# A change to a kernel

A Trainium2 kernel in raw Bass. Each change is traced through the code before it is run; then its result is given, and at the end why.

## The inputs

From the reference program:

~~~python
D_MODEL = 1024
BATCH = 1
SEQ = 256
DEPTH = 2
D_MIX = D_MODEL
DIFF_HEADS = 4
DIFF_QK_DIM = D_MIX // 16
DIFF_V_DIM = 2 * DIFF_QK_DIM
RET_HEADS = 4
RET_K_DIM = D_MIX // 16
RET_V_DIM = D_MIX // 8
D_FF = ((8 * D_MODEL // 3 + 255) // 256) * 256
Q_BLOCK = 128
RET_CHUNK = 128
NORM_EPS = 1e-6
HALF_STEP = 0.5
LAMBDA_INIT_STD = 0.1
DIFF_QK_W = DIFF_HEADS * 2 * DIFF_QK_DIM
DIFF_V_W = DIFF_HEADS * DIFF_V_DIM
RET_QK_W = RET_HEADS * RET_K_DIM
RET_V_W = RET_HEADS * RET_V_DIM
IN_COLS = 2 * DIFF_QK_W + DIFF_V_W + 2 * RET_QK_W + 2 * RET_V_W
OUT_ROWS = DIFF_V_W + RET_V_W
kernel_name = 'hymba_diffattn_retention_macaron'
_drawn_inputs = setup_inputs
def setup_inputs(seed: int = 0) -> dict:
    key = jax.random.key(seed)
    ks = jax.random.split(key, 20)
    f32 = jnp.float32
    def normal(k, shape, scale):
        return jax.random.normal(k, shape, f32) * scale
    def gain(k, shape):
        return 1.0 + 0.02 * jax.random.normal(k, shape, f32)
    return {
        'x': normal(ks[0], (BATCH, SEQ, D_MODEL), 1.0),
        'norm_ffn1': gain(ks[1], (DEPTH, D_MODEL)),
        'w1_gate': normal(ks[2], (DEPTH, D_MODEL, D_FF), D_MODEL ** -0.5),
        'w1_up': normal(ks[3], (DEPTH, D_MODEL, D_FF), D_MODEL ** -0.5),
        'w1_down': normal(ks[4], (DEPTH, D_FF, D_MODEL), D_FF ** -0.5),
        'norm_mix': gain(ks[5], (DEPTH, D_MODEL)),
        'w_in': normal(ks[6], (DEPTH, D_MODEL, IN_COLS), D_MODEL ** -0.5),
        'lambda_q1': normal(ks[7], (DEPTH, DIFF_QK_DIM), LAMBDA_INIT_STD),
        'lambda_k1': normal(ks[8], (DEPTH, DIFF_QK_DIM), LAMBDA_INIT_STD),
        'lambda_q2': normal(ks[9], (DEPTH, DIFF_QK_DIM), LAMBDA_INIT_STD),
        'lambda_k2': normal(ks[10], (DEPTH, DIFF_QK_DIM), LAMBDA_INIT_STD),
        'diff_subln': gain(ks[11], (DEPTH, DIFF_V_DIM)),
        'w_out': normal(ks[12], (DEPTH, OUT_ROWS, D_MODEL), OUT_ROWS ** -0.5),
        'norm_ffn2': gain(ks[13], (DEPTH, D_MODEL)),
        'w2_gate': normal(ks[14], (DEPTH, D_MODEL, D_FF), D_MODEL ** -0.5),
        'w2_up': normal(ks[15], (DEPTH, D_MODEL, D_FF), D_MODEL ** -0.5),
        'w2_down': normal(ks[16], (DEPTH, D_FF, D_MODEL), D_FF ** -0.5),
        'norm_final': gain(ks[17], (D_MODEL,)),
    }
def setup_inputs(seed=0):
    import zlib
    import numpy as np
    out = dict(_drawn_inputs(seed))
    spreads = {}
    factors = {'norm_ffn1': 3.58,
     'lambda_q2': 4.459,
     'diff_subln': 13.26,
     'norm_ffn2': 5.569,
     'norm_final': 8.251}
    for name, (base, spread) in spreads.items():
        noise = np.random.default_rng([zlib.crc32(name.encode()), seed]).standard_normal(out[name].shape)
        drawn = base * np.exp(spread * noise) if base else spread * noise
        out[name] = __import__('jax').numpy.asarray(drawn.astype(out[name].dtype))
    for name, factor in factors.items():
        out[name] = (out[name] * factor).astype(out[name].dtype)
    return out
~~~

## The kernel

This version passes the check below. Parts that the changes do not touch are left out, as marked.

~~~python
from contextlib import ExitStack
import numpy as np
import concourse.bass as bass
from concourse import mybir
F32 = mybir.dt.float32
F32R = mybir.dt.float32r
BF16 = mybir.dt.bfloat16
ALU = mybir.AluOpType
ACT = mybir.ActivationFunctionType
P = 128
D, SEQ, DEPTH = 1024, 256, 2
TT = SEQ // P
KT = D // P
F = ((8 * D // 3 + 255) // 256) * 256
CH = 256
STEPS = F // CH
HEADS = 4
QK = D // 16
V = 2 * QK
EPS = 1e-6
MASKED = -3.0e38
SCALE = QK ** -0.5
PIECE = 2048
RAW, SLOTS = 3, 6
AHEAD = 2
FFN_PIECES = 3 * STEPS
PROJ = 6
MIX_PIECES = 2 * (PROJ - 1) + 4 + 4
MIX0 = FFN_PIECES
FFN2 = MIX0 + MIX_PIECES
LP = FFN2 + FFN_PIECES
assert LP % SLOTS == 0 and STEPS % 2 == 1
LOOPED = (STEPS - 3) // 2
W0 = 2 * (PROJ - 1) + 4
SLOPES = [2.0 ** (-8.0 * (h + 1) / HEADS) for h in range(HEADS)]
LOG_DECAY = [float(np.log(1.0 - 2.0 ** (-5.0 - h))) for h in range(HEADS)]
LAM_INIT = [0.8 - 0.6 * float(np.exp(-0.3 * l)) for l in range(DEPTH)]
def build(nc, x_in, norm_ffn1, w1_gate, w1_up, w1_down, norm_mix, w_in, lam_q1, lam_k1, lam_q2, lam_k2,
          subln, w_out, norm_ffn2, w2_gate, w2_up, w2_down, norm_final, out):
    ctx = ExitStack()
    with ctx:
        def sb(name, shape, dt=F32):
            return ctx.enter_context(nc.sbuf_tensor(name, shape, dt))
        def sem(name):
            return ctx.enter_context(nc.semaphore(name))
# ... lines 46 to 52 left out
        aT_hi = sb("aT_hi", [P, 4, SEQ], F32R)
        aT_lo = sb("aT_lo", [P, 4, SEQ], F32R)
# ... lines 55 to 57 left out
        hidden = hid[:, 512:1024].rearrange("p (t n) -> p t n", t=TT)
# ... lines 59 to 62 left out
        qT = sb("qT", [P, HEADS, SEQ])
        kT = sb("kT", [P, HEADS, SEQ])
        rT = sb("rT", [P, 4, SEQ])
        bias8 = sb("bias8", [P, HEADS, SEQ])
        decay = sb("decay", [P, HEADS, SEQ])
        ident = sb("ident", [P, P])
        lams = qT[:, 0:2, :].rearrange("p a (b n) -> p (a b) n", b=2)
        gsub2 = sb("gsub2", [P, DEPTH, V])
        gsub = sb("gsub", [P, V])
        st = sb("st", [P, 64])
        ssq, rstd, tmp = st[:, 0:2], st[:, 2:4], st[:, 4:8]
        neg_half = st[:, 8:12]
        lam_dot, lam_exp, neg_init, neg_lam = st[:, 12:16], st[:, 16:20], st[:, 20:22], st[:, 22:23]
# ... lines 76 to 80 left out
        def z(h, c, a, b):
            o = ((h % 2) * 2 + c) * 384
            return wide[:, :, :].rearrange("p t n -> p (t n)")[:, o + a:o + b]
        def probsT(h, a, b):
            t = (qT, kT)[h % 2]
            return t[:, 2 * (h // 2):2 * (h // 2) + 2, :].rearrange("p a n -> p (a n)")[:, a:b]
        def retT(h, a, b):
            t = hid[:, :] if h < 2 else rqk[:, :, :].rearrange("p t n -> p (t n)")
            return t[:, (h % 2) * 384 + a:(h % 2) * 384 + b]
        acc = [ctx.enter_context(nc.psum_tensor(f"acc{i}", [P, 512], F32)) for i in range(4)]
        gu = [ctx.enter_context(nc.psum_tensor(f"gu{i}", [P, 512], F32)) for i in range(2)]
        tp = [ctx.enter_context(nc.psum_tensor(f"tp{i}", [P, 512], F32)) for i in range(2)]
# ... lines 93 to 99 left out
        slot_free = sem("slot_free")
        acc_ready, x_new, xg_ready, sq_done, rstd_done, xT_psum, xT_hi_done, xT_lo_done = (
            sem(n) for n in ("acc_ready", "x_new", "xg_ready", "sq_done", "rstd_done", "xT_psum", "xT_hi_done", "xT_lo_done"))
        rstd_tmp, normed = sem("rstd_tmp"), sem("normed")
        gu_ready, silu_done, hidden_done, hT_psum, hT_hi_done, hT_lo_done = (
            sem(n) for n in ("gu_ready", "silu_done", "hidden_done", "hT_psum", "hT_hi_done", "hT_lo_done"))
        proj_ready, proj_read = sem("proj_ready"), sem("proj_read")
        qkT_psum, qkT_done = sem("qkT_psum"), sem("qkT_done")
        scores_ready, max_done, negmax_done, exp_done, rec_steps, probs_part, probs_done = (
            sem(n) for n in ("scores_ready", "max_done", "negmax_done", "exp_done", "rec_steps", "probs_part", "probs_done"))
        probsT_psum, probsT_done, pv_ready, o_sq_done, o_rstd_done, o_done = (
            sem(n) for n in ("probsT_psum", "probsT_done", "pv_ready", "o_sq_done", "o_rstd_done", "o_done"))
        ret_ready, retT_done, ro_ready, ro_sq_done, ro_rstd_done, ro_done = (
# ... lines 113 to 117 left out
        PHASES = 3
        @block.sync
        def _(sp):
            sp.sem_inc(lo_done, RAW)
            sp.dma_start(x[:, 0, :], x_in[0, 0:P, :]).then_inc(x_loaded[0], 16)
            def load(layer, it, pos, srcs, n=PIECE):
                sp.wait_ge(lo_done, LP * layer + SLOTS * it + pos + 1)
                dst = raw[:, pos % RAW, 0:n]
                for half, src in enumerate(srcs):
                    if len(srcs[0].shape) == 3 and srcs[0].shape[1] == 4:
                        d = dst.rearrange("p (k g n) -> p k g n", k=4, g=2)[:, :, half, :]
                    else:
                        d = dst[:, half * n // 2:(half + 1) * n // 2]
                        if len(src.shape) == 3:
                            d = d.rearrange("p (k n) -> p k n", k=src.shape[1])
                    sp.dma_start(d, src).then_inc(raw_loaded[pos % RAW], 16)
            def ffn(layer, base, wg, wu, wd):
                def load_gu(it, pos, j):
                    for h in range(2):
                        rows = [w[layer, h * 512:(h + 1) * 512, bass.ds(j * CH, CH)].rearrange("(k p) n -> p k n", p=P)
                                for w in (wg, wu)]
                        load(layer, it, base + pos + h, rows)
                def load_down(it, pos, j):
                    load(layer, it, base + pos, [wd[layer, bass.ds(j * CH + k * P, P), :] for k in range(2)])
                load_gu(0, 0, 0)
                load_gu(0, 2, 1)
                load_down(0, 4, 0)
                with sp.Fori(0, LOOPED) as it:
                    for u in range(2):
                        load_gu(it, 5 + 3 * u, 2 * it + 2 + u)
                        load_down(it, 7 + 3 * u, 2 * it + 1 + u)
                e = FFN_PIECES - 4
                load_gu(0, e, STEPS - 1)
                load_down(0, e + 2, STEPS - 2)
                load_down(0, e + 3, STEPS - 1)
# ... lines 153 to 172 left out
        def _(pool):
            def load_gain(src):
                pool.dma_start(gain[:, :], src.partition_broadcast(P)).then_inc(gain_loaded, 16)
            def entry(q, tt):
                pool.wait_ge(sq_done, TT * q + tt + 1)
                nc.gpsimd.tensor_scalar(tmp[:, tt:tt + 1], ssq[:, tt:tt + 1], 1.0 / D, EPS, ALU.mult, ALU.add).then_inc(rstd_tmp, 1)
                pool.wait_ge(rstd_tmp, TT * q + tt + 1)
                nc.gpsimd.tensor_tensor(rstd[:, tt:tt + 1], tmp[:, tt:tt + 1], neg_half[:, 0:1], ALU.pow).then_inc(rstd_done, 1)
            def head_factor(layer, i, when, count, done):
                fs = slice(4 * i, 4 * i + 4)
                pool.wait_ge(when, count)
                nc.gpsimd.tensor_scalar(h_tmp[:, fs], h_ssq[:, fs], 1.0 / V, EPS, ALU.mult, ALU.add).then_inc(head_tmp, 1)
                pool.wait_ge(head_tmp, 4 * layer + i + 1)
                nc.gpsimd.tensor_tensor(h_rstd[:, fs], h_tmp[:, fs], neg_half, ALU.pow).then_inc(done, 1)
            nc.gpsimd.memset(ident[:, :], 0.0).then_inc(pool_steps, 1)
            nc.gpsimd.memset(neg_half, -0.5).then_inc(pool_steps, 1)
            pool.wait_ge(pool_steps, 2)
            nc.gpsimd.affine_select(out=ident[:, :], in_=ident[:, :], compare_op=ALU.not_equal, fill=1.0, base=0,
                                    pattern=[[-1, P]], channel_multiplier=1).then_inc(consts_made, 1)
            nc.gpsimd.iota(decay[:, :, :], pattern=[[0, HEADS], [1, SEQ]], base=0, channel_multiplier=-1,
                           allow_small_or_imprecise_dtypes=True).then_inc(pool_steps, 1)
            for i, lam in enumerate((lam_q1, lam_k1, lam_q2, lam_k2)):
                pool.dma_start(lams[:, i, :], lam.rearrange("l n -> (l n)").partition_broadcast(P)).then_inc(lam_loaded, 16)
            pool.dma_start(gsub2[:, :, :].rearrange("p l n -> p (l n)"),
                           subln.rearrange("l n -> (l n)").partition_broadcast(P)).then_inc(lam_loaded, 16)
            for l in range(DEPTH):
                nc.gpsimd.memset(neg_init[:, l:l + 1], -LAM_INIT[l]).then_inc(pool_steps, 1)
            for tt in range(TT):
                entry(0, tt)
            nc.gpsimd.iota(bias8[:, :, :], pattern=[[0, HEADS], [-1, SEQ]], base=P, channel_multiplier=1,
                           allow_small_or_imprecise_dtypes=True).then_inc(pool_steps, 1)
            pool.wait_ge(pool_steps, 4 + DEPTH)
            for h in range(HEADS):
                nc.gpsimd.tensor_scalar(bias8[:, h, :], bias8[:, h, :], -SLOPES[h] / SCALE, None, ALU.mult).then_inc(pool_steps, 1)
            pool.wait_ge(decay_exp, HEADS)
            nc.gpsimd.tensor_scalar(decay[:, :, :], decay[:, :, :], SCALE, None, ALU.mult).then_inc(pool_steps, 1)
            pool.wait_ge(pool_steps, 5 + HEADS + DEPTH)
            nc.gpsimd.affine_select(out=bias8[:, :, :], in_=bias8[:, :, :], compare_op=ALU.is_ge, fill=MASKED, base=P,
                                    pattern=[[0, HEADS], [-1, SEQ]], channel_multiplier=1).then_inc(consts_made, 1)
            nc.gpsimd.affine_select(out=decay[:, :, :], in_=decay[:, :, :], compare_op=ALU.is_ge, fill=0.0, base=0,
                                    pattern=[[0, HEADS], [1, SEQ]], channel_multiplier=-1).then_inc(consts_made, 1)
            def next_gain(q, src):
                pool.wait_ge(xg_ready, 4 * q + 4)
                load_gain(src)
            def mixer_and_ffn2_entry(layer):
                for tt in range(TT):
                    entry(3 * layer + 1, tt)
                next_gain(3 * layer + 1, norm_ffn2[layer, :])
                for pair in range(2):
                    head_factor(layer, pair, o_sq_done, 2 * layer + pair + 1, o_rstd_done)
                for tt in range(TT):
                    head_factor(layer, 2 + tt, ro_sq_done, 2 * layer + tt + 1, ro_rstd_done)
                for tt in range(TT):
                    entry(3 * layer + 2, tt)
            next_gain(0, norm_mix[0, :])
            mixer_and_ffn2_entry(0)
            if DEPTH > 1:
                with pool.Fori(1, DEPTH) as layer:
                    next_gain(3 * layer - 1, norm_ffn1[layer, :])
                    for tt in range(TT):
                        entry(3 * layer, tt)
                    next_gain(3 * layer, norm_mix[layer, :])
                    mixer_and_ffn2_entry(layer)
            next_gain(3 * DEPTH - 1, norm_final[:])
            for tt in range(TT):
                entry(3 * DEPTH, tt)
        @block.scalar
        def _(act):
            def split_hi(layer, pos, it=0, n=PIECE):
                act.wait_ge(raw_loaded[pos % RAW], 32 * (LP // RAW * layer + 2 * it + pos // RAW + 1))
                act.wait_ge(slot_free, LP * layer + SLOTS * it + pos + 1)
                nc.scalar.activation(w_hi[:, pos % SLOTS, 0:n], raw[:, pos % RAW, 0:n], ACT.Copy).then_inc(hi_done, 1)
            def ahead(layer, pos, some=range(AHEAD)):
                for p_ in some:
                    split_hi(layer, pos + p_)
            def ahead_after(layer, f, some):
                if f == 0:
                    ahead(layer, MIX0, some)
                else:
                    with act.If(layer < DEPTH - 1):
                        ahead(layer, LP, some)
            def squares(q, tt):
                if isinstance(q, int) and q == 0:
                    act.wait_ge(x_loaded[tt], 16)
                else:
                    act.wait_ge(x_new, 4 * (q - 1) + 2 * tt + 2)
                nc.scalar.activation(junk.bitcast(BF16)[:, tt * D:(tt + 1) * D], x[:, tt, :], ACT.Square, accum_out=ssq[:, tt:tt + 1]).then_inc(sq_done, 1)
            def xT_parts(q, tt):
                for half in range(2):
                    act.wait_ge(xT_psum, 4 * q + 2 * tt + half + 1)
                    nc.scalar.activation(xT_hi[:, 4 * half:4 * half + 4, tt * P:(tt + 1) * P],
                                         tp[half][:, :].rearrange("p (k n) -> p k n", k=4), ACT.Copy).then_inc(xT_hi_done, 1)
            def enter(q):
                for tt in range(TT):
                    xT_parts(q, tt)
                    squares(q, tt)
            def ffn(layer, f, base):
                s0 = STEPS * (2 * layer + f)
                def silu(s_, tt, it, pos):
                    if tt == 0:
                        act.wait_ge(gu_ready, s_ + 1)
                    else:
                        act.wait_ge(slot_free, SLOTS + LP * layer + SLOTS * it + base + pos + 1)
                    nc.scalar.activation(silu_g[:, tt, :], gu[tt][:, 0:CH], ACT.Silu, scale=rstd[:, tt:tt + 1]).then_inc(silu_done, 1)
                def hidden_hi(e, par, tt):
                    act.wait_ge(hT_psum, e + 1)
                    nc.scalar.activation(aT_hi[:, 2 * par:2 * par + 2, tt * P:(tt + 1) * P],
                                         tp[tt][:, 0:CH].rearrange("p (k n) -> p k n", k=2), ACT.Copy).then_inc(hT_hi_done, 1)
                def step(s_, par, it, pos, nxt):
                    silu(s_, 0, it, pos)
                    nxt(0)
                    silu(s_, 1, it, pos)
                    hidden_hi(2 * s_, par, 0)
                    nxt(1)
                    hidden_hi(2 * s_ + 1, par, 1)
                    nxt(2)
                def pieces(it, *lots):
                    return lambda i: None if lots[i] is None else split_hi(layer, base + lots[i], it)
                def last_lots(i):
                    if i == 0:
                        split_hi(layer, base + FFN_PIECES - 1)
                        ahead_after(layer, f, [0])
                    elif i == 1:
                        ahead_after(layer, f, [1])
                split_hi(layer, base + 2)
                act.wait_ge(rstd_done, TT * (3 * layer + 2 * f) + TT)
                step(s0, 0, 0, 1, pieces(0, 3, 4, None))
                step(s0 + 1, 1, 0, 3, pieces(0, 5, 6, 7))
                with act.Fori(0, LOOPED) as it:
                    for u in range(2):
                        p_ = 8 + 3 * u
                        step(s0 + 2 * it + 2 + u, u, it, 6 + 3 * u, pieces(it, p_, p_ + 1, p_ + 2))
                step(s0 + STEPS - 1, 0, 0, FFN_PIECES - 3, last_lots)
            def head_squares(n, src, done):
                dst, half = h_ssq[:, 4 * n:4 * n + 4], n % 2
                for i in range(4):
                    ins = nc.scalar.activation(junk[:, (4 * half + i) * P:(4 * half + i + 1) * P], src[:, i * P:(i + 1) * P], ACT.Square, accum_out=dst[:, i:i + 1])
                ins.then_inc(done, 1)
            def mixer(layer):
                def read_proj(c, tt, dst, func=ACT.Copy):
                    if tt == 0:
                        act.wait_ge(proj_ready, PROJ * layer + c + 1)
                    else:
                        act.wait_ge(slot_free, SLOTS + LP * layer + MIX0 + (2 * c + 2 if c < PROJ - 1 else W0))
                    nc.scalar.activation(dst, gu[tt][:, :], func, scale=rstd[:, tt:tt + 1]).then_inc(proj_read, 1)
                def exps(h):
                    act.wait_ge(negmax_done, HEADS * layer + h + 1)
                    for t, (a, b) in enumerate(((0, 256), (256, 384))):
                        for c in range(2):
                            i = (h % 2) * 4 + 2 * t + c
                            ins = nc.scalar.activation(z(h, c, a, b), z(h, c, a, b), ACT.Exp, bias=nmx[:, i:i + 1],
                                                       accum_out=sums[:, i:i + 1])
                    ins.then_inc(exp_done, 1)
                def read_probsT(h):
                    act.wait_ge(probsT_psum, HEADS * layer + h + 1)
                    nc.scalar.activation(probsT(h, 0, 384), tp[h % 2][:, 0:384], ACT.Copy).then_inc(probsT_done, 1)
                def mixed_hi(n, dst, src):
                    act.wait_ge(mT_psum, 4 * layer + n + 1)
                    nc.scalar.activation(dst, src[:, :].rearrange("p (k n) -> p k n", k=4), ACT.Copy).then_inc(mT_hi_done, 1)
                def prep(pos, n=PIECE):
                    split_hi(layer, MIX0 + pos, 0, n)
                act.wait_ge(rstd_done, TT * (3 * layer + 1) + TT)
                prep(2)
                for c, dst in enumerate((dq_dk[:, :, 0:512], dq_dk[:, :, 512:1024], dv[:, :, :])):
                    for tt in range(TT):
                        prep(2 * c + 3 + tt)
                        read_proj(c, tt, dst[:, tt, :])
                act.wait_ge(lam_steps, 2 * DEPTH)
                own = bass.ds(2 * layer, 2)
                nc.scalar.activation(lam_exp[:, own], lam_dot[:, own], ACT.Exp).then_inc(lam_exped, 1)
# ... lines 343 to 352 left out
                prep(13, PIECE // 2)
                act.wait_ge(pv_ready, 2 * layer + 1)
                head_squares(0, gu[1], o_sq_done)
                read_probsT(2)
                read_probsT(3)
                prep(14)
                read_proj(5, 0, gate[:, 0, :], ACT.Silu)
                act.wait_ge(pv_ready, 2 * layer + 2)
                head_squares(1, acc[0], o_sq_done)
                for tt in range(TT):
                    act.wait_ge(o_rstd_done, 2 * layer + tt + 1)
                    act.wait_ge(ro_ready, 2 * layer + tt + 1)
                    head_squares(2 + tt, tp[tt], ro_sq_done)
# ... lines 366 to 396 left out
        def _(dve):
            def split_lo(layer, pos, it=0, n=PIECE):
                dve.wait_ge(hi_done, LP * layer + SLOTS * it + pos + 1)
                nc.vector.tensor_tensor(w_lo[:, pos % SLOTS, 0:n], raw[:, pos % RAW, 0:n],
                                        w_hi[:, pos % SLOTS, 0:n].bitcast(F32), ALU.subtract).then_inc(lo_done, 1)
            def ahead(layer, pos, some=range(AHEAD)):
                for p_ in some:
                    split_lo(layer, pos + p_)
            def ahead_after(layer, f, some):
                if f == 0:
                    ahead(layer, MIX0, some)
                else:
                    with dve.If(layer < DEPTH - 1):
                        ahead(layer, LP, some)
            def lo_of(dst, src, hi, done):
                nc.vector.tensor_tensor(dst, src, hi.bitcast(F32), ALU.subtract).then_inc(done, 1)
            def residual(q, tt, factor, used):
                if factor is None:
                    dve.wait_ge(x_loaded[tt], 16)
                    dve.wait_ge(gain0_loaded, 16)
                else:
                    dve.wait_ge(gain_loaded, 16 * q)
                for half in range(2):
                    cols = slice(half * 512, (half + 1) * 512)
                    if factor is not None:
                        if (tt, half) != (1, 1):
                            dve.wait_ge(acc_ready, 3 * (q - 1) + 2 * tt + half + 1)
                        else:
                            dve.wait_ge(slot_free, SLOTS + used)
                        nc.vector.scalar_tensor_tensor(x[:, tt, cols], acc[2 * tt + half][:, :], factor, x[:, tt, cols],
                                                       ALU.mult, ALU.add).then_inc(x_new, 1)
                        dve.wait_ge(x_new, 4 * (q - 1) + 2 * tt + half + 1)
                    nc.vector.tensor_tensor(wide[:, tt, cols], x[:, tt, cols], gain[:, cols], ALU.mult).then_inc(xg_ready, 1)
            def xT_parts(q, tt):
                for half in range(2):
                    dve.wait_ge(xT_hi_done, 4 * q + 2 * tt + half + 1)
                    ks = slice(4 * half, 4 * half + 4)
                    lo_of(xT_lo[:, ks, tt * P:(tt + 1) * P], tp[half][:, :].rearrange("p (k n) -> p k n", k=4),
                          xT_hi[:, ks, tt * P:(tt + 1) * P], xT_lo_done)
            def enter(q, factor, used):
                for tt in range(TT):
                    residual(q, tt, factor, used)
                    xT_parts(q, tt)
            def ffn(layer, f, base):
                e0 = 2 * STEPS * (2 * layer + f)
                def hide(e, tt):
                    dve.wait_ge(silu_done, e + 1)
                    nc.vector.scalar_tensor_tensor(hidden[:, tt, :], gu[tt][:, CH:2 * CH], rstd[:, tt:tt + 1], silu_g[:, tt, :],
                                                   ALU.mult, ALU.mult).then_inc(hidden_done, 1)
                def hidden_lo(e, par, tt):
                    dve.wait_ge(hT_hi_done, e + 1)
                    ks = slice(2 * par, 2 * par + 2)
                    lo_of(aT_lo[:, ks, tt * P:(tt + 1) * P], tp[tt][:, 0:CH].rearrange("p (k n) -> p k n", k=2),
                          aT_hi[:, ks, tt * P:(tt + 1) * P], hT_lo_done)
                def step(e, par, it, nxt):
                    hide(e, 0)
                    nxt(0)
                    hide(e + 1, 1)
                    hidden_lo(e, par, 0)
                    nxt(1)
                    hidden_lo(e + 1, par, 1)
                    nxt(2)
                def pieces(it, *lots):
                    return lambda i: None if lots[i] is None else split_lo(layer, base + lots[i], it)
                def last_lots(i):
                    if i == 0:
                        split_lo(layer, base + FFN_PIECES - 1)
                        ahead_after(layer, f, [0])
                    elif i == 1:
                        ahead_after(layer, f, [1])
                split_lo(layer, base + 2)
                step(e0, 0, 0, pieces(0, 3, 4, None))
                step(e0 + 2, 1, 0, pieces(0, 5, 6, 7))
                with dve.Fori(0, LOOPED) as it:
                    for u in range(2):
                        p_ = 8 + 3 * u
                        step(e0 + 4 * it + 4 + 2 * u, u, it, pieces(it, p_, p_ + 1, p_ + 2))
                step(e0 + 2 * (STEPS - 1), 0, 0, last_lots)
            def mixer(layer):
                def prep(pos, n=PIECE):
                    split_lo(layer, MIX0 + pos, 0, n)
                def read_qkT(n, dst):
                    dve.wait_ge(qkT_psum, 6 * layer + n + 1)
                    nc.vector.tensor_copy(dst, tp[n % 2][:, :].rearrange("p (k n) -> p k n", k=4)).then_inc(qkT_done, 1)
                def biased_max(h):
# ... lines 482 to 492 left out
                    dve.wait_ge(max_done, 4 * (HEADS * layer + h + 1))
                    nc.vector.tensor_scalar(nmx[:, hs], mx[:, hs], -1.0, None, ALU.mult).then_inc(negmax_done, 1)
                def probs(h):
                    hs = slice((h % 2) * 4, (h % 2) * 4 + 4)
# ... lines 497 to 500 left out
                    odd = rec[:, (h % 2) * 4 + 1:(h % 2) * 4 + 4:2]
                    nc.vector.tensor_scalar(odd, odd, neg_lam, None, ALU.mult).then_inc(rec_steps, 1)
                    for t, (a, b) in enumerate(((0, 256), (256, 384))):
                        i = (h % 2) * 4 + 2 * t
                        nc.vector.tensor_scalar(z(h, 0, a, b), z(h, 0, a, b), rec[:, i:i + 1], None, ALU.mult).then_inc(probs_part, 1)
                    dve.wait_ge(rec_steps, 2 * g + 2)
                    for t, (a, b) in enumerate(((0, 256), (256, 384))):
                        i = (h % 2) * 4 + 2 * t + 1
                        dve.wait_ge(probs_part, 2 * g + t + 1)
                        nc.vector.scalar_tensor_tensor(z(h, 0, a, b), z(h, 1, a, b), rec[:, i:i + 1], z(h, 0, a, b),
                                                       ALU.mult, ALU.add).then_inc(probs_done, 1)
                def diff_norm(pair, src):
                    dve.wait_ge(o_rstd_done, 2 * layer + pair + 1)
                    for t in range(TT):
                        for hh in range(2):
                            i = 2 * t + hh
                            ins = nc.vector.scalar_tensor_tensor(
                                dv[:, t, (2 * pair + hh) * V:(2 * pair + hh + 1) * V], src[:, i * V:(i + 1) * V],
                                h_rstd[:, 4 * pair + i:4 * pair + i + 1], gsub[:, :], ALU.mult, ALU.mult)
                    ins.then_inc(o_done, 1)
                def mixed_lo(n, dst, hi, src):
                    dve.wait_ge(mT_hi_done, 4 * layer + n + 1)
                    lo_of(dst, src[:, :].rearrange("p (k n) -> p k n", k=4), hi, mT_lo_done)
# ... lines 524 to 600 left out
            for tt in range(TT):
                dve.wait_ge(rstd_done, TT * q + tt + 1)
                dve.wait_ge(xg_ready, 4 * q + 2 * tt + 2)
                for half in range(2):
                    cols = slice(half * 512, (half + 1) * 512)
                    nc.vector.tensor_scalar(x[:, tt, cols], wide[:, tt, cols], rstd[:, tt:tt + 1], None, ALU.mult).then_inc(normed, 1)
        @block.tensor
        def _(pe):
            def three(out_, s_hi, s_lo, m_hi, m_lo, first, last):
                nc.tensor.matmul(out_, s_hi, m_hi, start=first, stop=False)
                nc.tensor.matmul(out_, s_hi, m_lo, start=False, stop=False)
                return nc.tensor.matmul(out_, s_lo, m_hi, start=False, stop=last)
            def piece_ready(layer, pos, it=0):
                pe.wait_ge(lo_done, LP * layer + SLOTS * it + pos + 1 + RAW)
            def enter_T(q, tt):
                for half in range(2):
                    pe.wait_ge(xg_ready, 4 * q + 2 * tt + half + 1)
                    if tt:
                        pe.wait_ge(xT_lo_done, 4 * q + half + 1)
                    for k in range(4):
                        c = (4 * half + k) * P
                        ins = nc.tensor.transpose(tp[half][:, k * P:(k + 1) * P], wide[:, tt, c:c + P], ident[:, :])
                    ins.then_inc(xT_psum, 1)
            def project(layer, it, tt, pos, n_pieces, ready, hook=None, entry=None):
                kk = KT // n_pieces
                for h in range(n_pieces):
                    slot = (pos + h) % SLOTS
                    if tt == 0:
                        piece_ready(layer, pos + h, it)
                    for k in range(kk):
                        kt = h * kk + k
                        if entry is not None and kt in (0, KT // 2):
                            pe.wait_ge(xT_lo_done, 4 * entry + 2 * tt + (kt > 0) + 1)
                        if hook and kt == KT // 2:
                            hook()
                        cs, ts = slice(k * 512, (k + 1) * 512), slice(tt * P, (tt + 1) * P)
                        ins = three(gu[tt][:, :], xT_hi[:, kt, ts], xT_lo[:, kt, ts], w_hi[:, slot, cs], w_lo[:, slot, cs],
                                    kt == 0, kt == KT - 1)
                    if tt == 1:
                        ins.then_inc(slot_free, 1)
                if tt == 0:
                    ins.then_inc(ready, 1)
            def add_rows(layer, it, tt, pos, src_hi, src_lo, k0, first=False, last=False):
                if tt == 0:
                    piece_ready(layer, pos, it)
                slot = pos % SLOTS
                for half in range(2):
                    for k in range(2):
                        cs, ts = slice(k * D + half * 512, k * D + (half + 1) * 512), slice(tt * P, (tt + 1) * P)
                        ins = three(acc[2 * tt + half][:, :], src_hi[:, k0 + k, ts], src_lo[:, k0 + k, ts],
                                    w_hi[:, slot, cs], w_lo[:, slot, cs], first and k == 0, last and k == 1)
                    if (tt, half) == (1, 1):
                        ins.then_inc(slot_free, 1)
                    elif last:
                        ins.then_inc(acc_ready, 1)
            def ffn(layer, f, base):
                e0 = 2 * STEPS * (2 * layer + f)
                q = 3 * layer + 2 * f
                def up(e, it, pos, tt, hook=None, guard=True, entry=None):
                    if guard:
                        pe.wait_ge(hidden_done, e - 1)
                    project(layer, it, tt, base + pos, 2, gu_ready, hook, entry)
                def hidden_T(e, tt, guard=True):
                    pe.wait_ge(hidden_done, e + 1)
                    if guard:
                        pe.wait_ge(hT_lo_done, e - 1)
                    for k in range(2):
                        ins = nc.tensor.transpose(tp[tt][:, k * P:(k + 1) * P], hidden[:, tt, k * P:(k + 1) * P], ident[:, :])
                    ins.then_inc(hT_psum, 1)
                def down(e, it, pos, par, tt, **kw):
                    pe.wait_ge(hT_lo_done, e + 1)
                    add_rows(layer, it, tt, base + pos, aT_hi, aT_lo, 2 * par, **kw)
                up(e0, 0, 0, 0, lambda: enter_T(q, 1), guard=False, entry=q)
                up(e0 + 1, 0, 0, 1, guard=False, entry=q)
                hidden_T(e0, 0, guard=False)
                up(e0 + 2, 0, 2, 0, lambda: hidden_T(e0 + 1, 1, guard=False))
                up(e0 + 3, 0, 2, 1)
                for tt in range(TT):
                    hidden_T(e0 + 2 + tt, tt)
                    down(e0 + tt, 0, 4, 0, tt, first=True)
                with pe.Fori(0, LOOPED) as it:
                    for u in range(2):
                        e = e0 + 4 * it + 4 + 2 * u
                        for tt in range(TT):
                            up(e + tt, it, 5 + 3 * u, tt)
                        for tt in range(TT):
                            hidden_T(e + tt, tt)
                            down(e - 2 + tt, it, 7 + 3 * u, 1 - u, tt)
                e, p_ = e0 + 2 * (STEPS - 1), FFN_PIECES - 4
                for tt in range(TT):
                    up(e + tt, 0, p_, tt)
                for tt in range(TT):
                    if tt == 0:
                        hidden_T(e, 0)
                    down(e - 2 + tt, 0, p_ + 2, 1, tt)
                    if tt == 0:
                        hidden_T(e + 1, 1)
                    if tt:
                        enter_T(q + 1, 0)
                    down(e + tt, 0, p_ + 3, 0, tt, last=True)
            def mixer(layer):
                q = 3 * layer + 1
                n_read = 2 * PROJ * layer
                def block_of(c, tt, hook=None):
                    if c:
                        pe.wait_ge(proj_read, n_read + 2 * c - 1 + tt)
                    project(layer, 0, tt, MIX0 + 2 * c, 2 if c < PROJ - 1 else 4, proj_ready, hook, None if c else q)
                def transposes(dst, srcs, done):
                    for i, src in enumerate(srcs):
                        ins = nc.tensor.transpose(dst[:, i * P:(i + 1) * P], src, ident[:, :])
                    ins.then_inc(done, 1)
                def four(src):
                    return [src[:, i * P:(i + 1) * P] for i in range(4)]
                def scores(h):
                    for a, b, qt in ((0, SEQ, 1), (SEQ, 384, 0)):
                        for c in range(2):
                            rows = slice(c * QK, (c + 1) * QK)
                            ins = nc.tensor.matmul(acc[2 * (h % 2) + c][:, a:b], qT[rows, h, qt * P:(qt + 1) * P],
                                                   kT[rows, h, 0:b - a], start=True, stop=True)
                    ins.then_inc(scores_ready, 1)
                def transpose_probs(h):
                    pe.wait_ge(probs_done, 2 * (HEADS * layer + h) + 2)
                    transposes(tp[h % 2], [z(h, 0, i * P, (i + 1) * P) for i in range(3)], probsT_psum)
                def causal(dst, done):
                    for cols, pairs in dst:
                        for i, (blk, vt) in enumerate(pairs):
                            ins = nc.tensor.matmul(cols, blk, vt, start=i == 0, stop=i == len(pairs) - 1)
                    ins.then_inc(done, 1)
# ... lines 729 to 738 left out
                def qk_T(c, tt):
                    pe.wait_ge(proj_read, n_read + 2 * c - 1 + tt)
                    if c == 2:
                        pe.wait_ge(qkT_done, 6 * layer + tt + 1)
                    transposes(tp[tt], four(dq_dk[:, tt, (c - 1) * 512:c * 512]), qkT_psum)
# ... lines 744 to 788 left out
                def diff_T():
                    pe.wait_ge(o_done, 2 * layer + 2)
                    for tt in range(TT):
                        transposes(acc[2 + tt], four(dv[:, tt, :]), mT_psum)
# ... lines 793 to 812 left out
_INS = ['x', 'norm_ffn1', 'w1_gate', 'w1_up', 'w1_down', 'norm_mix', 'w_in', 'lambda_q1', 'lambda_k1', 'lambda_q2',
        'lambda_k2', 'diff_subln', 'w_out', 'norm_ffn2', 'w2_gate', 'w2_up', 'w2_down', 'norm_final']
def kernel(**inputs):
# ... lines 816 to 821 left out
    for name in _INS:
        a = _np.ascontiguousarray(inputs[name])
        arrays[f"in_{name}_dram"] = a
        args.append(nc.dram_tensor(f"in_{name}_dram", a.shape, _mybir.dt.from_np(a.dtype), kind="ExternalInput").ap())
    out = nc.dram_tensor("out_0_dram", (1, 256, 1024), _mybir.dt.float32, kind="ExternalOutput").ap()
# ... lines 827 to 830 left out
~~~

## The check

Each version is built for the chip and then run in the instruction-level simulator with its race detector on. The run must end, and the outputs must be finite and agree with the reference within bounds. A version can fail by a data race, a semaphore race, a deadlock, NaN or inf, wrong values, a read of memory that it has not written, or a refusal by the build. The simulator fills memory that was never written with NaN and refuses most reads of bytes that still belong to an earlier tile.

## Change 1, to the kernel above

~~~diff
--- before.py
+++ after.py
@@ -5,6 +5,7 @@
 F32 = mybir.dt.float32
 F32R = mybir.dt.float32r
 BF16 = mybir.dt.bfloat16
+U16 = mybir.dt.uint16
 ALU = mybir.AluOpType
 ACT = mybir.ActivationFunctionType
 P = 128
@@ -66,6 +67,9 @@
         bias8 = sb("bias8", [P, HEADS, SEQ])
         decay = sb("decay", [P, HEADS, SEQ])
         ident = sb("ident", [P, P])
+        halves = kT[:, 0:2, :].rearrange("p a n -> p (a n)").bitcast(U16).rearrange("p (t h n) -> p t h n", t=TT, h=2)
+        halvesT = kT[:, 2:4, :].rearrange("p a n -> p (a n)").bitcast(U16).rearrange("p (t h n) -> p t h n", t=TT, h=2)
+        hidT = qT[:, 2:4, :]
         lams = qT[:, 0:2, :].rearrange("p a (b n) -> p (a b) n", b=2)
         gsub2 = sb("gsub2", [P, DEPTH, V])
         gsub = sb("gsub", [P, V])
@@ -103,6 +107,8 @@
         rstd_tmp, normed = sem("rstd_tmp"), sem("normed")
         gu_ready, silu_done, hidden_done, hT_psum, hT_hi_done, hT_lo_done = (
             sem(n) for n in ("gu_ready", "silu_done", "hidden_done", "hT_psum", "hT_hi_done", "hT_lo_done"))
+        halves_done, halvesT_loaded, hidT_done, dT_hi_done, dT_lo_done = (
+            sem(n) for n in ("halves_done", "halvesT_loaded", "hidT_done", "dT_hi_done", "dT_lo_done"))
         proj_ready, proj_read = sem("proj_ready"), sem("proj_read")
         qkT_psum, qkT_done = sem("qkT_psum"), sem("qkT_done")
         scores_ready, max_done, negmax_done, exp_done, rec_steps, probs_part, probs_done = (
@@ -184,6 +190,30 @@
                 nc.gpsimd.tensor_scalar(h_tmp[:, fs], h_ssq[:, fs], 1.0 / V, EPS, ALU.mult, ALU.add).then_inc(head_tmp, 1)
                 pool.wait_ge(head_tmp, 4 * layer + i + 1)
                 nc.gpsimd.tensor_tensor(h_rstd[:, fs], h_tmp[:, fs], neg_half, ALU.pow).then_inc(done, 1)
+            def next_gain(q, src):
+                pool.wait_ge(xg_ready, 4 * q + 4)
+                load_gain(src)
+            def turn_out(d, e, tt):
+                pool.wait_ge(hidden_done, e + 1)
+                nc.gpsimd.tensor_copy(halves[:, tt, :, :], hidden[:, tt, :].bitcast(U16).rearrange("p (n h) -> p h n", h=2)).then_inc(halves_done, 1)
+            def turn_back(d, tt):
+                pool.wait_ge(halvesT_loaded, 16 * d + 16)
+                nc.gpsimd.tensor_copy(hidT[:, tt, :].bitcast(U16).rearrange("p (n h) -> p h n", h=2), halvesT[:, tt, :, :]).then_inc(hidT_done, 1)
+            def step(d, e, again=True):
+                for tt in range(TT):
+                    turn_out(d + tt, e + tt, tt)
+                for tt in range(TT):
+                    if again:
+                        pool.wait_ge(dT_lo_done, d + tt - 1)
+                    turn_back(d + tt, tt)
+            def first_steps(layer, f):
+                i = 2 * layer + f
+                step(2 * (STEPS - 1) * i, 2 * STEPS * i, False)
+            def ffn(layer, f):
+                i = 2 * layer + f
+                d0, e0 = 2 * (STEPS - 1) * i, 2 * STEPS * i
+                with pool.Fori(1, STEPS - 1) as s_:
+                    step(2 * s_ + d0, 2 * s_ + e0)
             nc.gpsimd.memset(ident[:, :], 0.0).then_inc(pool_steps, 1)
             nc.gpsimd.memset(neg_half, -0.5).then_inc(pool_steps, 1)
             pool.wait_ge(pool_steps, 2)
@@ -199,6 +229,8 @@
                 nc.gpsimd.memset(neg_init[:, l:l + 1], -LAM_INIT[l]).then_inc(pool_steps, 1)
             for tt in range(TT):
                 entry(0, tt)
+            next_gain(0, norm_mix[0, :])
+            first_steps(0, 0)
             nc.gpsimd.iota(bias8[:, :, :], pattern=[[0, HEADS], [-1, SEQ]], base=P, channel_multiplier=1,
                            allow_small_or_imprecise_dtypes=True).then_inc(pool_steps, 1)
             pool.wait_ge(pool_steps, 4 + DEPTH)
@@ -211,9 +243,6 @@
                                     pattern=[[0, HEADS], [-1, SEQ]], channel_multiplier=1).then_inc(consts_made, 1)
             nc.gpsimd.affine_select(out=decay[:, :, :], in_=decay[:, :, :], compare_op=ALU.is_ge, fill=0.0, base=0,
                                     pattern=[[0, HEADS], [1, SEQ]], channel_multiplier=-1).then_inc(consts_made, 1)
-            def next_gain(q, src):
-                pool.wait_ge(xg_ready, 4 * q + 4)
-                load_gain(src)
             def mixer_and_ffn2_entry(layer):
                 for tt in range(TT):
                     entry(3 * layer + 1, tt)
@@ -224,16 +253,17 @@
                     head_factor(layer, 2 + tt, ro_sq_done, 2 * layer + tt + 1, ro_rstd_done)
                 for tt in range(TT):
                     entry(3 * layer + 2, tt)
-            next_gain(0, norm_mix[0, :])
-            mixer_and_ffn2_entry(0)
-            if DEPTH > 1:
-                with pool.Fori(1, DEPTH) as layer:
-                    next_gain(3 * layer - 1, norm_ffn1[layer, :])
+            for layer in range(DEPTH):
+                if layer:
                     for tt in range(TT):
                         entry(3 * layer, tt)
                     next_gain(3 * layer, norm_mix[layer, :])
-                    mixer_and_ffn2_entry(layer)
-            next_gain(3 * DEPTH - 1, norm_final[:])
+                    first_steps(layer, 0)
+                ffn(layer, 0)
+                mixer_and_ffn2_entry(layer)
+                next_gain(3 * layer + 2, norm_ffn1[layer + 1, :] if layer < DEPTH - 1 else norm_final[:])
+                first_steps(layer, 1)
+                ffn(layer, 1)
             for tt in range(TT):
                 entry(3 * DEPTH, tt)
         @block.scalar
@@ -267,25 +297,43 @@
                     xT_parts(q, tt)
                     squares(q, tt)
             def ffn(layer, f, base):
-                s0 = STEPS * (2 * layer + f)
+                i = 2 * layer + f
+                s0, d0 = STEPS * i, 2 * (STEPS - 1) * i
                 def silu(s_, tt, it, pos):
                     if tt == 0:
                         act.wait_ge(gu_ready, s_ + 1)
                     else:
                         act.wait_ge(slot_free, SLOTS + LP * layer + SLOTS * it + base + pos + 1)
                     nc.scalar.activation(silu_g[:, tt, :], gu[tt][:, 0:CH], ACT.Silu, scale=rstd[:, tt:tt + 1]).then_inc(silu_done, 1)
-                def hidden_hi(e, par, tt):
-                    act.wait_ge(hT_psum, e + 1)
+                def turn(d, tt):
+                    act.wait_ge(halves_done, d + 1)
+                    act.dma_start(halvesT[:, tt, :, :].rearrange("p h (k n) -> p (h k) n", k=2),
+                                  halves[:, tt, :, :].rearrange("p h n -> p (h n)"), transpose=True).then_inc(halvesT_loaded, 16)
+                def turned_hi(d, par, tt):
+                    act.wait_ge(hidT_done, d + 1)
+                    nc.scalar.activation(aT_hi[:, 2 * par:2 * par + 2, tt * P:(tt + 1) * P],
+                                         hidT[:, tt, :].rearrange("p (k n) -> p k n", k=2), ACT.Copy).then_inc(dT_hi_done, 1)
+                def last_hi(par, tt):
+                    act.wait_ge(hT_psum, 2 * i + tt + 1)
                     nc.scalar.activation(aT_hi[:, 2 * par:2 * par + 2, tt * P:(tt + 1) * P],
                                          tp[tt][:, 0:CH].rearrange("p (k n) -> p k n", k=2), ACT.Copy).then_inc(hT_hi_done, 1)
-                def step(s_, par, it, pos, nxt):
+                def step(s_, d, par, it, pos, nxt):
+                    silu(s_, 0, it, pos)
+                    nxt(0)
+                    turn(d, 0)
+                    silu(s_, 1, it, pos)
+                    nxt(1)
+                    turn(d + 1, 1)
+                    turned_hi(d, par, 0)
+                    nxt(2)
+                    turned_hi(d + 1, par, 1)
+                def last_step(s_, par, it, pos, nxt):
                     silu(s_, 0, it, pos)
                     nxt(0)
                     silu(s_, 1, it, pos)
-                    hidden_hi(2 * s_, par, 0)
+                    last_hi(par, 0)
                     nxt(1)
-                    hidden_hi(2 * s_ + 1, par, 1)
-                    nxt(2)
+                    last_hi(par, 1)
                 def pieces(it, *lots):
                     return lambda i: None if lots[i] is None else split_hi(layer, base + lots[i], it)
                 def last_lots(i):
@@ -296,13 +344,13 @@
                         ahead_after(layer, f, [1])
                 split_hi(layer, base + 2)
                 act.wait_ge(rstd_done, TT * (3 * layer + 2 * f) + TT)
-                step(s0, 0, 0, 1, pieces(0, 3, 4, None))
-                step(s0 + 1, 1, 0, 3, pieces(0, 5, 6, 7))
+                step(s0, d0, 0, 0, 1, pieces(0, 3, 4, None))
+                step(s0 + 1, d0 + 2, 1, 0, 3, pieces(0, 5, 6, 7))
                 with act.Fori(0, LOOPED) as it:
                     for u in range(2):
                         p_ = 8 + 3 * u
-                        step(s0 + 2 * it + 2 + u, u, it, 6 + 3 * u, pieces(it, p_, p_ + 1, p_ + 2))
-                step(s0 + STEPS - 1, 0, 0, FFN_PIECES - 3, last_lots)
+                        step(s0 + 2 * it + 2 + u, d0 + 4 * it + 4 + 2 * u, u, it, 6 + 3 * u, pieces(it, p_, p_ + 1, p_ + 2))
+                last_step(s0 + STEPS - 1, 0, 0, FFN_PIECES - 3, last_lots)
             def head_squares(n, src, done):
                 dst, half = h_ssq[:, 4 * n:4 * n + 4], n % 2
                 for i in range(4):
@@ -438,24 +486,39 @@
                     residual(q, tt, factor, used)
                     xT_parts(q, tt)
             def ffn(layer, f, base):
-                e0 = 2 * STEPS * (2 * layer + f)
-                def hide(e, tt):
+                i = 2 * layer + f
+                e0, d0 = 2 * STEPS * i, 2 * (STEPS - 1) * i
+                def hide(e, tt, guard=None):
                     dve.wait_ge(silu_done, e + 1)
+                    if guard is not None:
+                        dve.wait_ge(halves_done, guard)
                     nc.vector.scalar_tensor_tensor(hidden[:, tt, :], gu[tt][:, CH:2 * CH], rstd[:, tt:tt + 1], silu_g[:, tt, :],
                                                    ALU.mult, ALU.mult).then_inc(hidden_done, 1)
-                def hidden_lo(e, par, tt):
-                    dve.wait_ge(hT_hi_done, e + 1)
+                def turned_lo(d, par, tt):
+                    dve.wait_ge(dT_hi_done, d + 1)
+                    ks = slice(2 * par, 2 * par + 2)
+                    lo_of(aT_lo[:, ks, tt * P:(tt + 1) * P], hidT[:, tt, :].rearrange("p (k n) -> p k n", k=2),
+                          aT_hi[:, ks, tt * P:(tt + 1) * P], dT_lo_done)
+                def last_lo(par, tt):
+                    dve.wait_ge(hT_hi_done, 2 * i + tt + 1)
                     ks = slice(2 * par, 2 * par + 2)
                     lo_of(aT_lo[:, ks, tt * P:(tt + 1) * P], tp[tt][:, 0:CH].rearrange("p (k n) -> p k n", k=2),
                           aT_hi[:, ks, tt * P:(tt + 1) * P], hT_lo_done)
-                def step(e, par, it, nxt):
-                    hide(e, 0)
+                def step(e, d, par, it, nxt, guard=True):
+                    hide(e, 0, d - 1 if guard else None)
                     nxt(0)
-                    hide(e + 1, 1)
-                    hidden_lo(e, par, 0)
+                    hide(e + 1, 1, d if guard else None)
                     nxt(1)
-                    hidden_lo(e + 1, par, 1)
+                    turned_lo(d, par, 0)
                     nxt(2)
+                    turned_lo(d + 1, par, 1)
+                def last_step(e, d, par, nxt):
+                    hide(e, 0, d - 1)
+                    nxt(0)
+                    hide(e + 1, 1, d)
+                    last_lo(par, 0)
+                    nxt(1)
+                    last_lo(par, 1)
                 def pieces(it, *lots):
                     return lambda i: None if lots[i] is None else split_lo(layer, base + lots[i], it)
                 def last_lots(i):
@@ -465,13 +528,13 @@
                     elif i == 1:
                         ahead_after(layer, f, [1])
                 split_lo(layer, base + 2)
-                step(e0, 0, 0, pieces(0, 3, 4, None))
-                step(e0 + 2, 1, 0, pieces(0, 5, 6, 7))
+                step(e0, d0, 0, 0, pieces(0, 3, 4, None), False)
+                step(e0 + 2, d0 + 2, 1, 0, pieces(0, 5, 6, 7))
                 with dve.Fori(0, LOOPED) as it:
                     for u in range(2):
                         p_ = 8 + 3 * u
-                        step(e0 + 4 * it + 4 + 2 * u, u, it, pieces(it, p_, p_ + 1, p_ + 2))
-                step(e0 + 2 * (STEPS - 1), 0, 0, last_lots)
+                        step(e0 + 4 * it + 4 + 2 * u, d0 + 4 * it + 4 + 2 * u, u, it, pieces(it, p_, p_ + 1, p_ + 2))
+                last_step(e0 + 2 * (STEPS - 1), d0 + 2 * (STEPS - 1), 0, last_lots)
             def mixer(layer):
                 def prep(pos, n=PIECE):
                     split_lo(layer, MIX0 + pos, 0, n)
@@ -654,50 +717,46 @@
                     elif last:
                         ins.then_inc(acc_ready, 1)
             def ffn(layer, f, base):
-                e0 = 2 * STEPS * (2 * layer + f)
+                i = 2 * layer + f
+                e0, d0 = 2 * STEPS * i, 2 * (STEPS - 1) * i
                 q = 3 * layer + 2 * f
                 def up(e, it, pos, tt, hook=None, guard=True, entry=None):
                     if guard:
                         pe.wait_ge(hidden_done, e - 1)
                     project(layer, it, tt, base + pos, 2, gu_ready, hook, entry)
-                def hidden_T(e, tt, guard=True):
+                def hidden_T(e, tt):
                     pe.wait_ge(hidden_done, e + 1)
-                    if guard:
-                        pe.wait_ge(hT_lo_done, e - 1)
                     for k in range(2):
                         ins = nc.tensor.transpose(tp[tt][:, k * P:(k + 1) * P], hidden[:, tt, k * P:(k + 1) * P], ident[:, :])
                     ins.then_inc(hT_psum, 1)
-                def down(e, it, pos, par, tt, **kw):
-                    pe.wait_ge(hT_lo_done, e + 1)
+                def down(ready, it, pos, par, tt, **kw):
+                    pe.wait_ge(*ready)
                     add_rows(layer, it, tt, base + pos, aT_hi, aT_lo, 2 * par, **kw)
                 up(e0, 0, 0, 0, lambda: enter_T(q, 1), guard=False, entry=q)
                 up(e0 + 1, 0, 0, 1, guard=False, entry=q)
-                hidden_T(e0, 0, guard=False)
-                up(e0 + 2, 0, 2, 0, lambda: hidden_T(e0 + 1, 1, guard=False))
+                up(e0 + 2, 0, 2, 0)
                 up(e0 + 3, 0, 2, 1)
                 for tt in range(TT):
-                    hidden_T(e0 + 2 + tt, tt)
-                    down(e0 + tt, 0, 4, 0, tt, first=True)
+                    down((dT_lo_done, d0 + tt + 1), 0, 4, 0, tt, first=True)
                 with pe.Fori(0, LOOPED) as it:
                     for u in range(2):
-                        e = e0 + 4 * it + 4 + 2 * u
+                        n = 4 * it + 4 + 2 * u
                         for tt in range(TT):
-                            up(e + tt, it, 5 + 3 * u, tt)
+                            up(e0 + n + tt, it, 5 + 3 * u, tt)
                         for tt in range(TT):
-                            hidden_T(e + tt, tt)
-                            down(e - 2 + tt, it, 7 + 3 * u, 1 - u, tt)
+                            down((dT_lo_done, d0 + n - 1 + tt), it, 7 + 3 * u, 1 - u, tt)
                 e, p_ = e0 + 2 * (STEPS - 1), FFN_PIECES - 4
                 for tt in range(TT):
                     up(e + tt, 0, p_, tt)
                 for tt in range(TT):
                     if tt == 0:
                         hidden_T(e, 0)
-                    down(e - 2 + tt, 0, p_ + 2, 1, tt)
+                    down((dT_lo_done, d0 + 2 * (STEPS - 1) - 1 + tt), 0, p_ + 2, 1, tt)
                     if tt == 0:
                         hidden_T(e + 1, 1)
                     if tt:
                         enter_T(q + 1, 0)
-                    down(e + tt, 0, p_ + 3, 0, tt, last=True)
+                    down((hT_lo_done, 2 * i + tt + 1), 0, p_ + 3, 0, tt, last=True)
             def mixer(layer):
                 q = 3 * layer + 1
                 n_read = 2 * PROJ * layer
~~~

### Trace

1. The hunks in order.
 - `U16` is added.
 - New views: `halves` on kT[:, 0:2], `halvesT` on kT[:, 2:4], `hidT` on qT[:, 2:4].
 - New semaphores: `halves_done`, `halvesT_loaded`, `hidT_done`, `dT_hi_done`, `dT_lo_done`.
 - Pool: `turn_out`, `turn_back`, `step`, `first_steps` and `ffn` are added. `next_gain` moves earlier, and the layer loop becomes a Python loop.
 - ACT: `turn` (transposing DMA), `turned_hi`, `last_hi`.
 - DVE: `hide` gains a guard; `turned_lo` and `last_lo` are added.
 - PE: `hidden_T` remains only for the last step, and `down` takes a (semaphore, count) pair.

2. Constants. F = (2730+255)//256*256 = 2816, so STEPS = 11 and LOOPED = 4. FFN_PIECES = 33, MIX_PIECES = 10+8 = 18, LP = 84, which is 6*14. Each FFN has 10 turned steps (20 turns) and one PE-turned step, so d0 = 20i and e0 = 22i. Pool runs step 0 in `first_steps` and 1..9 in `Fori(1, STEPS - 1)`: 20 turns, which matches. `hT_lo_done` now counts two per FFN, and `2 * i + tt + 1` matches that.

3. Shapes and values. kT[:, 0:2, :] holds 512 fp32, or 1024 u16 = 2*2*256. `turn_out` splits each word into its two u16 halves; u16 is exact through fp32. The DMA takes [128, 512] of 2-byte elements to [128, 4, 128]. Block (h, k) at partition p then holds halves[n, h, 128k+p]. `turn_back` re-interleaves, giving hidT[p, 128k+n] = hidden[n, 128k+p], the layout PE gave in `tp`. The engine is ACT (HWDGE), the destination is SBUF, the dtype is two bytes, and there are 128 partitions. The Trainium skill names bf16 and fp16 as its 2-byte examples; u16 has the same width. All transposes go on one queue, so the two-stream corruption does not arise.

4. Is qT/kT storage shared safely with the mixer? Before the mixer, DVE `read_qkT` waits `qkT_psum`, issued by PE after every `down`. Those waited `dT_lo_done`, which follows `dT_hi_done`, `hidT_done` and `halvesT_loaded`. After the mixer, `turn_out` waits `hidden_done`, behind silu and `gu_ready`, behind PE's reads of `probsT`. `lams` lies in qT[:, 0:2], disjoint from `hidT`. Closed in both directions.

5. Is `hidden` overwritten while Pool reads it? `hide(e, 0, d - 1 ...)` waits `halves_done` ≥ d-1, so turn d-2 (same tt) has been copied out. For step 1 of the first FFN, d = 2: count 1, turn 0. The last step uses the same rule with d = 20: count 19, turn 18. Good.

6. Is aT rewritten under a `down`? `turned_hi` of step s follows `gu_ready` of up(s). PE order is up(s), down(s-1), so down(s-2), the same parity, precedes up(s). Good. For `tp`, the removed `hT_lo_done` guard protected repeated `hidden_T`. The remaining one per FFN follows the `xT_lo_done` waits made by `entry=q` in both first projections.

7. Does the pipeline stall? Step 0 on ACT: silu, piece 3, turn 0, silu, piece 4, turn 1, `turned_hi`. Pool's turn_out(1) needs `hide` tt=1, which needs silu tt=1, issued after turn 0, and turn 0 needs only halves_done 1. Step 2 (pos 8, 9, 10): pos 10 needs five freed slots, including piece 4 from down(0), whose `dT_lo_done` 2 came from step 0. Last looped step: 29, 30, 31, then 32. DVE follows the same piece order. No cycle is seen.

8. Pool now runs `first_steps(0, 0)` before `wait_ge(decay_exp, HEADS)` and the remaining steps after it. The increment of `decay_exp` is in a part left out. If ACT made it only after its FFN this would stall; the printed lines do not decide it, and no finding rests on it.

9. `halvesT_loaded`: can one wait be met by different increments? ACT's `turn(d, 0)` and `turn(d + 1, 1)` both do `.then_inc(halvesT_loaded, 16)`. Between them stand silu tt=1, a split and `act.wait_ge(halves_done, d + 2)`. Nothing there waits for the first DMA to land: Pool's `step` does both `turn_out` calls before either `turn_back`, so halves_done d+2 does not depend on `halvesT_loaded`. Both DMAs can therefore be in flight.

10. First trip: Pool's first wait is `halvesT_loaded` ≥ 16 for turn 0, reading halvesT[:, 0]. With 128 partitions each DMA posts its 16 as sixteen separate +1s. If Pool reaches the wait after turn 1 is issued, which it does since turn_out(1) precedes it, twelve from DMA 0 and four from DMA 1 make 16. Bytes of halvesT[:, 0] may then be stale; on the first trip they were never written. A middle trip, d = 10: wait 176, with DMAs 10 and 11 both adding from 160, is the same. The wait of the second turn, 16*(d+1)+16, is the full sum and is sound.

11. Could one queue's order save it? The Trainium skill's DMA page says completion is not FIFO per issuing engine and names two in-flight DMAs sharing one semaphore as the failing pattern, one semaphore per in-flight slot being its advice. In the untouched code `raw_loaded[pos % RAW]` and `x_loaded[tt]` are arrays by slot, and `gain_loaded` has one load outstanding. The new semaphore is a single one over two slots, so the question stays open as a fault.

12. Is DMA source reuse affected? Next-step `turn_out(d+2)` rewrites halves[:, 0] after the full-sum wait of turn d+1, so both reads are done by then. The fault is confined to the tt=0 wait in each step.

13. Weighing. Transposed layout, buffer sharing and slot order hold. The wait for turn d on `halvesT_loaded` can be met partly by turn d+1's increments, in the first step of the first FFN and on every step after it. The resulting unordered read of halvesT is a consequence of that wait. The forecast is a semaphore race; the remaining chance is that the detector credits one queue with in-order completion.

Verdict before the run: it fails with a semaphore race (chance of passing: 21 in 100).

### Result

The version failed with a semaphore race.

~~~text
SemaphoreRace: Pool (I-669) waits for semaphore $134 halvesT_loaded >= 16, which can be met by Activation (I-1018) (incremented it to 16) and also by Activation (I-1031) (incremented it to 32): on hardware the wait may pass after either.
~~~

## Trying a fix

Step 10 found it: I-1018 is turn 0's DMA and I-1031 turn 1's, both on `halvesT_loaded`, met by `turn_back`'s wait for 16. A repair must count each slot's DMAs separately. Slot semaphores do this without holding `turn_back(d, 0)` for turn 1's DMA.

~~~diff
--- before.py
+++ after.py
@@ -108,6 +108,7 @@
         gu_ready, silu_done, hidden_done, hT_psum, hT_hi_done, hT_lo_done = (
             sem(n) for n in ("gu_ready", "silu_done", "hidden_done", "hT_psum", "hT_hi_done", "hT_lo_done"))
-        halves_done, halvesT_loaded, hidT_done, dT_hi_done, dT_lo_done = (
-            sem(n) for n in ("halves_done", "halvesT_loaded", "hidT_done", "dT_hi_done", "dT_lo_done"))
+        halves_done, hidT_done, dT_hi_done, dT_lo_done = (
+            sem(n) for n in ("halves_done", "hidT_done", "dT_hi_done", "dT_lo_done"))
+        halvesT_loaded = [sem(f"halvesT_loaded{i}") for i in range(TT)]
         proj_ready, proj_read = sem("proj_ready"), sem("proj_read")
         qkT_psum, qkT_done = sem("qkT_psum"), sem("qkT_done")
@@ -198,5 +199,5 @@
                 nc.gpsimd.tensor_copy(halves[:, tt, :, :], hidden[:, tt, :].bitcast(U16).rearrange("p (n h) -> p h n", h=2)).then_inc(halves_done, 1)
             def turn_back(d, tt):
-                pool.wait_ge(halvesT_loaded, 16 * d + 16)
+                pool.wait_ge(halvesT_loaded[tt], 8 * (d - tt) + 16)
                 nc.gpsimd.tensor_copy(hidT[:, tt, :].bitcast(U16).rearrange("p (n h) -> p h n", h=2), halvesT[:, tt, :, :]).then_inc(hidT_done, 1)
             def step(d, e, again=True):
@@ -309,5 +310,5 @@
                     act.wait_ge(halves_done, d + 1)
                     act.dma_start(halvesT[:, tt, :, :].rearrange("p h (k n) -> p (h k) n", k=2),
-                                  halves[:, tt, :, :].rearrange("p h n -> p (h n)"), transpose=True).then_inc(halvesT_loaded, 16)
+                                  halves[:, tt, :, :].rearrange("p h n -> p (h n)"), transpose=True).then_inc(halvesT_loaded[tt], 16)
                 def turned_hi(d, par, tt):
                     act.wait_ge(hidT_done, d + 1)
~~~

`turn_back` gets d + tt, so each slot waits for 16, 32 and so on, 16 per step across all FFNs. ACT's `turned_hi` orders the next DMA of a slot after Pool's wait, so only one is in flight per slot. One more semaphore is used. The first race may have hidden a wrong transpose layout, a stall at `decay_exp`, whose increment is not printed, or another sharing fault; none is seen in the printed lines, so a pass is likelier. Chance of passing: 77 in 100.

The patched version passed the check.

The run confirms the slot semaphores and their counts 16, 32, 48 in the simulator; the patched version was not run on a chip. The patch cures the fault and keeps the change whole, both DMAs still overlapping. "A repair must count each slot's DMAs separately" is too strong: waiting for both DMAs' full sum before the first `turn_back` would also close it, at the cost of more order. No other printed place needs mending.

## Why change 1 failed

The deciding rule is on the Trainium skill's DMA page: a DMA posts its 16 as single increments from engines that finish independently, so two in flight can fill one wait together. Before the change no DMA was involved here: PE transposed `hidden`, and each wait on `hT_psum` counted increments of one in-order engine. A chip is exposed too: Pool could copy `halvesT[:, 0]` before all of it has landed.

The trace in hindsight. The forecast was right. Steps 9 and 10 decided it and hold on the two DMAs outstanding and the first wait. The recount agrees: 11 steps, 20 turns per FFN, LP = 84, wait 176 at d = 10.

One clause of step 10 is false: it says Pool reaches the wait after turn 1 is issued "since turn_out(1) precedes it". ACT issues turn 1 only after that `turn_out` has incremented `halves_done`, so Pool may reach the wait first; the race needs only that turn 1's increments are ordered neither after the wait nor after turn 0's increments.

Step 8 left open a stall at `decay_exp`, which rests on left-out lines. The patched version keeps that Pool order and ran to its end, so the question is settled for the simulator; so is the u16 transpose of step 3, for the build and the simulator only. Step 13's doubt about one queue's order is settled by the message.

To carry over. When a change adds DMAs on one semaphore, check whether the second's increments are ordered after the wait for the first, or after the first's full count; if neither holds, a wait for less than the sum of both does not prove that the first has landed.
